# A change to a kernel

A Trainium2 kernel in Tile. Each change is traced through the code before it is run; then its result is given, and at the end why.

## The inputs

From the reference program:

~~~python
D_MODEL = 1024
BATCH = 1
SEQ = 512
DEPTH = 2
HEAD_DIM = 64
SB_HEADS = 6
RET_HEADS = 6
SB_WIDTH = SB_HEADS * HEAD_DIM
RET_WIDTH = RET_HEADS * HEAD_DIM
S5_WIDTH = D_MODEL - SB_WIDTH - RET_WIDTH
S5_GROUP_CH = 16
S5_GROUPS = S5_WIDTH // S5_GROUP_CH
S5_STATE = 64
D_MIX = SB_WIDTH + RET_WIDTH + S5_WIDTH
D_IN = 3 * SB_WIDTH + 4 * RET_WIDTH + S5_WIDTH
D_FF = ((8 * D_MODEL + 3 * 256 - 1) // (3 * 256)) * 256
CHUNK = 128
N_META = 16
PAD_FRONT = CHUNK - N_META
ROPE_BASE = 10000.0
RMS_EPS = 1e-6
kernel_name = "hymba_sb_retention_s5_hybrid"
_drawn_inputs = setup_inputs
def setup_inputs(seed: int = 0) -> dict:
    key = jax.random.key(seed)
    ks = jax.random.split(key, 24)
    f32 = jnp.float32
    def nrm(k, shape, scale):
        return scale * jax.random.normal(k, shape, f32)
    return {
        'x': nrm(ks[0], (BATCH, SEQ, D_MODEL), 1.0),
        'meta_tokens': nrm(ks[1], (N_META, D_MODEL), 1.0),
        'norm1_g': 1.0 + nrm(ks[2], (DEPTH, D_MODEL), 0.02),
        'w_in': nrm(ks[3], (DEPTH, D_MODEL, D_IN), D_MODEL ** -0.5),
        'sb_q_g': 1.0 + nrm(ks[4], (DEPTH, HEAD_DIM), 0.02),
        'sb_k_g': 1.0 + nrm(ks[5], (DEPTH, HEAD_DIM), 0.02),
        'ret_q_g': 1.0 + nrm(ks[6], (DEPTH, HEAD_DIM), 0.02),
        'ret_k_g': 1.0 + nrm(ks[7], (DEPTH, HEAD_DIM), 0.02),
        'ret_out_g': 1.0 + nrm(ks[8], (DEPTH, RET_WIDTH), 0.02),
        's5_lam_re': -0.5 + nrm(ks[9], (DEPTH, S5_GROUPS, S5_STATE), 0.01),
        's5_lam_im': math.pi * jnp.arange(S5_STATE, dtype=f32) + nrm(ks[10], (DEPTH, S5_GROUPS, S5_STATE), 0.01),
        's5_log_dt': jax.random.uniform(ks[11], (DEPTH, S5_GROUPS), f32, math.log(1e-3), math.log(1e-1)),
        's5_b_re': nrm(ks[12], (DEPTH, S5_GROUPS, S5_STATE, S5_GROUP_CH), (2 * S5_GROUP_CH) ** -0.5),
        's5_b_im': nrm(ks[13], (DEPTH, S5_GROUPS, S5_STATE, S5_GROUP_CH), (2 * S5_GROUP_CH) ** -0.5),
        's5_c_re': nrm(ks[14], (DEPTH, S5_GROUPS, S5_GROUP_CH, S5_STATE), (2 * S5_STATE) ** -0.5),
        's5_c_im': nrm(ks[15], (DEPTH, S5_GROUPS, S5_GROUP_CH, S5_STATE), (2 * S5_STATE) ** -0.5),
        's5_d': nrm(ks[16], (DEPTH, S5_WIDTH), 1.0),
        's5_w_glu': nrm(ks[17], (DEPTH, S5_WIDTH, S5_WIDTH), S5_WIDTH ** -0.5),
        'w_out': nrm(ks[18], (DEPTH, D_MIX, D_MODEL), D_MIX ** -0.5),
        'norm2_g': 1.0 + nrm(ks[19], (DEPTH, D_MODEL), 0.02),
        'w_gate': nrm(ks[20], (DEPTH, D_MODEL, D_FF), D_MODEL ** -0.5),
        'w_up': nrm(ks[21], (DEPTH, D_MODEL, D_FF), D_MODEL ** -0.5),
        'w_down': nrm(ks[22], (DEPTH, D_FF, D_MODEL), D_FF ** -0.5),
    }
def setup_inputs(seed=0):
    import zlib
    import numpy as np
    out = dict(_drawn_inputs(seed))
    spreads = {}
    factors = {'sb_q_g': 8.0,
     'sb_k_g': 8.0,
     'ret_q_g': 5.453,
     'ret_k_g': 5.286,
     'ret_out_g': 5.764,
     's5_lam_re': 64.0,
     's5_lam_im': 30.096,
     's5_log_dt': 31.4,
     's5_b_re': 43.872,
     's5_b_im': 43.472,
     's5_c_re': 42.568,
     's5_c_im': 42.696,
     'norm2_g': 2.967}
    for name, (base, spread) in spreads.items():
        noise = np.random.default_rng([zlib.crc32(name.encode()), seed]).standard_normal(out[name].shape)
        drawn = base * np.exp(spread * noise) if base else spread * noise
        out[name] = jnp.asarray(drawn.astype(out[name].dtype))
    for name, factor in factors.items():
        out[name] = (out[name] * factor).astype(out[name].dtype)
    return out
~~~

## The kernel

This version passes the check below. Parts that the changes do not touch are left out, as marked.

~~~python
import math
from contextlib import ExitStack
import concourse.bass as bass
import concourse.tile as tile
from concourse import mybir
from concourse._compat import with_exitstack
F32 = mybir.dt.float32
F32R = mybir.dt.float32r
BF16 = mybir.dt.bfloat16
AF = mybir.ActivationFunctionType
ALU = mybir.AluOpType
PSUM = bass.MemoryType.PSUM
P = 128
NM = 16
S = 512
T = NM + S
DM = 1024
KD = DM // P
DFF = 2816
NF = DFF // P
HALF = T // 2
NT_SLOTS = 55
TICKS = 6
LANES = 2
HOLD = (2, 1)
WENG = (1,)
HN = 'VV'
LEAD = 0
HOP = 150
DMA = 2500
SQ = 1
AHEAD = 3
EPS = 1e-6
Q = 4
NCH = T // Q
C_SQ, C_SK, C_SV, C_RQ, C_RK, C_RV, C_RG, C_U = 0, 384, 768, 1152, 1536, 1920, 2304, 2688
LAYERS = 2
OUT_PARTS = ((6, 7), (0, 1, 2), (3, 4, 5))
FF_PARTS = (8, 8, 6)
KT0 = [0, 128, 256, 384, 400]
G_A = [(0, 0, 272, 0), (1, 128, 272, 272), (2, 256, 272, 416)]
G_B1 = [(0, 272, 528, 0), (1, 272, 528, 256)]
G_B2 = [(2, 272, 528, 0), (3, 384, 528, 256), (4, 512, 528, 400)]
def width(g):
    return g[-1][3] + g[-1][2] - g[-1][1]
def proj_order():
    o = [("u", 0), ("u", 1)]
    for p in range(3):
        o += [("sq", p), ("sk", p), ("sv", p)]
    for p in range(3):
        o += [("rq", p), ("rk", p), ("rv", p), ("rg", p)]
    return o
def mlp_order():
    o, f0, late = [], 0, []
    for nf in FF_PARTS:
        for f in range(f0, f0 + nf):
            o += [("gate", f, f0, nf), ("up", f, f0, nf)]
            if f == f0:
                o += late
        late = [("down", m, f0, nf) for m in range(KD)]
        f0 += nf
    return o + late
COL = {"sq": C_SQ, "sk": C_SK, "sv": C_SV, "rq": C_RQ, "rk": C_RK, "rv": C_RV, "rg": C_RG, "u": C_U}
@with_exitstack
def hybrid_kernel(ctx, tc, A, out, dbg=None):
    nc = tc.nc
    busy = {"PE": 0.0, "V": 0.0, "SC": 0.0, "G": 0.0}
    now = [None]
    def spend(key, ns):
        t = now[0]
        start = max(busy[key], busy["PE"], t[1] if t else 0.0)
        busy[key] = start + ns
        if t:
            t[1] = start + ns + HOP
    class Timed:
        def __init__(self, eng, key, fixed, each):
            self.eng, self.key, self.fixed, self.each = eng, key, fixed, each
        def __getattr__(self, name):
            f = getattr(self.eng, name)
            def issue(*a, **k):
                o = k.get("out", a[0] if a else None)
                n = 1
                for d in o.shape[1:]:
                    n *= d
                spend(self.key, self.fixed + self.each * n)
                return f(*a, **k)
            return issue
    V = Timed(nc.vector, "V", 70, 1.05)
    SC = Timed(nc.scalar, "SC", 180, 0.7)
    G = Timed(nc.gpsimd, "G", 110, 2.1)
    def mm(out, lhsT, rhs, start, stop):
        n = out.shape[-1] / 2.4
        spend("PE", 2 * max(107.0, 2 * n) if rhs.dtype == F32 else max(107.0, n) + 3)
        nc.tensor.matmul(out, lhsT=lhsT, rhs=rhs, start=start, stop=stop)
    class TE:
        @staticmethod
        def transpose(*a):
            spend("PE", 110)
            nc.tensor.transpose(*a)
    cp = ctx.enter_context(tc.tile_pool(name="cp", bufs=1))
    hp = ctx.enter_context(tc.tile_pool(name="hp", bufs=1))
    tp = ctx.enter_context(tc.tile_pool(name="tp", bufs=NT_SLOTS))
    gp = ctx.enter_context(tc.tile_pool(name="gp", bufs=6))
    vp = ctx.enter_context(tc.tile_pool(name="vp", bufs=2))
    wr = ctx.enter_context(tc.tile_pool(name="wr", bufs=3))
    wh = ctx.enter_context(tc.tile_pool(name="wh", bufs=3))
    wl = ctx.enter_context(tc.tile_pool(name="wl", bufs=3))
    mx = ctx.enter_context(tc.tile_pool(name="mx", bufs=8, space=PSUM))
    nc.scalar.preload_act_table_set("natural_log_exp_and_others")
    uid = [0]
    def nm(s):
        uid[0] += 1
        return f"{s}_{uid[0]}"
    def tt(s="t"):
        return tp.tile([P, T], F32, tag="t", name=nm(s))
    def bank(s="b"):
        return mx.tile([P, 512], F32, tag="mx", name=nm(s))
    tasks = []
    def spawn(gen, at=0.0):
        tasks.append([gen, at, None])
    def tick(most=TICKS):
        done = 0
        for t in list(tasks):
            if done < most and t[1] <= busy["PE"] + LEAD and (t[2] is None or t[2]()):
                tasks.remove(t)
                now[0] = t
                try:
                    t[2] = next(t[0])
                    tasks.append(t)
                except StopIteration:
                    pass
                now[0] = None
                done += 1
        return done
    def drain(until=None):
        while tasks and not (until and until()):
            if not tick():
                later = [t[1] for t in tasks if t[2] is None or t[2]()]
                if not later:
                    raise RuntimeError("nothing can go on")
                busy["PE"] = max(busy["PE"], min(later) - LEAD)
    def R_(ap):
        return ap.bitcast(F32R)
    def dump(name, ap):
        if dbg is not None and name in dbg:
            nc.sync.dma_start(out=dbg[name], in_=ap)
    def const(shape, dt, name):
        return cp.tile(shape, dt, tag=name, name=name)
    ident = const([P, P], F32, "ident")
    G.memset(ident, 1.0)
    G.affine_select(out=ident, in_=ident, pattern=[[-1, P]], base=0, channel_multiplier=1,
                    compare_op=ALU.is_equal, fill=0.0)
    identb = const([P, P], BF16, "identb")
    V.tensor_copy(out=identb, in_=ident)
# ... lines 155 to 159 left out
        for j, q0, q1, o0 in g:
# ... lines 161 to 168 left out
    G.affine_select(out=keep, in_=keep, pattern=[[1, P]], base=0, channel_multiplier=-1,
                    compare_op=ALU.is_ge, fill=0.0)
    tri_f = tt("trif")
    G.memset(tri_f[:, :2 * P], -1.0)
    G.affine_select(out=tri_f[:, :P], in_=tri_f[:, :P], pattern=[[-1, P]], base=0, channel_multiplier=1,
                    compare_op=ALU.is_gt, fill=0.0)
    G.affine_select(out=tri_f[:, P:2 * P], in_=tri_f[:, P:2 * P], pattern=[[1, P]], base=0, channel_multiplier=-1,
                    compare_op=ALU.is_ge, fill=0.0)
    tri = const([P, P], F32R, "tri")
    V.tensor_copy(out=tri, in_=tri_f[:, :P])
    tric = const([P, P], F32R, "tric")
    V.tensor_copy(out=tric, in_=tri_f[:, P:2 * P])
# ... lines 181 to 185 left out
    V.tensor_copy(out=meanw, in_=tri_f[:, :P])
    blk = const([P, P], F32R, "blk")
    V.tensor_copy(out=blk, in_=tri_f[:, P:2 * P])
# ... lines 189 to 193 left out
    h = [hp.tile([P, T], F32, tag=f"h{k}", name=f"h{k}") for k in range(KD)]
    def wunit(src, kt, c, lo_eng, pieces=1):
        r = wr.tile([P, 1024], F32, tag="wr", name=nm("wr"))
        a = wh.tile([P, 1024], F32R, tag="wh", name=nm("wh"))
        b = wl.tile([P, 1024], F32R, tag="wl", name=nm("wl"))
# ... lines 199 to 207 left out
        SC.copy(out=a[:, :n], in_=r[:, :n])
# ... lines 209 to 211 left out
    for l in range(LAYERS):
        for i, (n, p) in enumerate(proj_order()):
            plan.append((A["w_in"][l, COL[n] // P + p], KD, P, G if plan and WENG[i % len(WENG)] else V))
        for ks in OUT_PARTS:
            for m in range(KD):
                plan.append((A["w_out"][l, m, :, ks[0]:ks[0] + len(ks), :], len(ks), P, G if m % 2 else V))
        for kind, i, f0, nf in mlp_order():
            if kind == "down":
# ... lines 220 to 223 left out
    def ahead(n=AHEAD):
        while len(ready) < min(used[0] + n, len(plan)):
            ready.append(wunit(*plan[len(ready)], pieces=1 if ready else 4))
    def weight():
        used[0] += 1
        ahead()
        w = ready[used[0] - 1]
        ready[used[0] - 1] = None
        return w
    def open_ps(nt, s="pj"):
        return [bank(s), bank(s)] if nt == T else [bank(s)]
    def spans(nt):
        return [(0, HALF), (HALF, HALF)] if nt == T else [(0, nt)]
    def mm3(ps, w, x, c0=0, nt=T, first=True, last=True, ticks=TICKS):
        a, b = w
        xh, xl = x
        kt = len(xh)
        for k in range(kt):
            if k:
                tick(ticks)
            for i, (wt, xt) in enumerate(((a, xh), (a, xl), (b, xh))):
                for p, (c, n) in zip(ps, spans(nt)):
                    mm(p[:, :n], lhsT=wt[:, k, :], rhs=xt[k][:, c0 + c:c0 + c + n],
                       start=first and k == 0 and i == 0, stop=last and k == kt - 1 and i == 2)
    def split(src, n=T, lo_eng=None):
        a, b = tt("hi"), tt("lo")
        SC.copy(out=R_(a[:, :n]), in_=src[:, :n])
        (lo_eng or V).tensor_tensor(out=R_(b[:, :n]), in0=src[:, :n], in1=a[:, :n], op=ALU.subtract)
        return R_(a), R_(b)
    def slow_split(src, n=T, lo_eng=None):
        a, b = tt("hi"), tt("lo")
        SC.copy(out=R_(a[:, :n]), in_=src[:, :n])
        yield
        (lo_eng or V).tensor_tensor(out=R_(b[:, :n]), in0=src[:, :n], in1=a[:, :n], op=ALU.subtract)
        yield
        return R_(a), R_(b)
    def rs_from(ps, dst, c0, n):
        SC.activation(dst[:, c0:c0 + n], ps, AF.Ln, bias=epsb)
    def rs_exp(dst):
        SC.activation(dst, dst, AF.Exp, scale=-0.5)
    class Norm:
        def __init__(self, l, gcol):
            self.xh, self.xl = [], []
            self.rr, self.col = tt("R"), gcol + 8 * l
            self.acc = [tt("acc"), tt("acc")]
        def parts(self, k):
            a, b = tt("xh"), tt("xl")
            g = cols[:, self.col + k:self.col + k + 1]
            SC.activation(R_(a), h[k], AF.Copy, scale=g)
            V.scalar_tensor_tensor(out=R_(b), in0=h[k], scalar=g, in1=a, op0=ALU.mult, op1=ALU.subtract)
            self.xh.append(R_(a))
            self.xl.append(R_(b))
        def square(self, k):
            a, e = self.acc[k % 2], (G, V)[k % 2]
            if k < 2:
                SC.activation(a, h[k], AF.Square)
            else:
                s = tt("sq")
                SC.activation(s, h[k], AF.Square)
                e.tensor_tensor(out=a, in0=a, in1=s, op=ALU.add)
        def finish(self):
            a, b = self.acc
            V.tensor_tensor(out=a, in0=a, in1=b, op=ALU.add)
            a, b = split(a)
            for i in range(2):
                ps = bank("nps")
                c = slice(HALF * i, HALF * i + HALF)
                mm(ps[:, :HALF], lhsT=meanw, rhs=a[:, c], start=True, stop=False)
                mm(ps[:, :HALF], lhsT=meanw, rhs=b[:, c], start=False, stop=True)
                rs_from(ps[:, :HALF], self.rr, HALF * i, HALF)
            rs_exp(self.rr)
        @property
        def x(self):
            return self.xh, self.xl
    def headnorm(t, gcol):
        s = tt("hsq")
        if HN[0] == 'A':
            SC.activation(s, t, AF.Square)
        else:
            (G if HN[0] == 'G' else V).tensor_tensor(out=s, in0=t, in1=t, op=ALU.mult)
        yield
        a, b = yield from slow_split(s, T, G if HN[1] == 'G' else V)
        pss = []
        for i in range(2):
            ps = bank("hps")
            c = slice(HALF * i, HALF * i + HALF)
            mm(ps[:, :HALF], lhsT=blk, rhs=a[:, c], start=True, stop=False)
            mm(ps[:, :HALF], lhsT=blk, rhs=b[:, c], start=False, stop=True)
            pss.append(ps)
        yield
        for i, ps in enumerate(pss):
            rs_from(ps[:, :HALF], s, HALF * i, HALF)
        rs_exp(s)
        yield
        V.scalar_tensor_tensor(out=t, in0=t, scalar=cols[:, gcol:gcol + 1], in1=s, op0=ALU.mult, op1=ALU.mult)
        yield
    def sigmoid(dst, src, scale):
        SC.activation(dst, src, AF.Exp, scale=-scale)
        SC.activation(dst, dst, AF.Ln, bias=oneb)
        SC.activation(dst, dst, AF.Exp, scale=-1.0)
    def s5_scalars():
        W = 16
        w = cp.tile([P, 13 * W], F32, tag="s5w", name="s5w")
        dt, x, th, kf, t1, t2, den, fr, fi, sn, cs, q2, pw = (w[:, W * i:W * i + W] for i in range(13))
        big = cp.tile([P, 25 * W], F32, tag="s5p", name="s5p")
        cu, su, mg, ar, ai = (big[:, 5 * W * i:5 * W * i + 5 * W] for i in range(5))
        e = V
        def mul(o, a, b):
            e.tensor_tensor(out=o, in0=a, in1=b, op=ALU.mult)
        def add(o, a, b):
            e.tensor_tensor(out=o, in0=a, in1=b, op=ALU.add)
        def sub(o, a, b):
            e.tensor_tensor(out=o, in0=a, in1=b, op=ALU.subtract)
        def aff(o, a, m, c):
            e.tensor_scalar(out=o, in0=a, scalar1=m, scalar2=c, op0=ALU.mult, op1=ALU.add)
# ... lines 339 to 344 left out
        MAGIC = 12582912.0
# ... lines 346 to 369 left out
        def cmul(o, a, b):
            mul(t1, m_(cu, a), m_(cu, b))
            mul(t2, m_(su, a), m_(su, b))
            sub(m_(cu, o), t1, t2)
            mul(t1, m_(cu, a), m_(su, b))
            mul(t2, m_(su, a), m_(cu, b))
            add(m_(su, o), t1, t2)
            mul(m_(mg, o), m_(mg, a), m_(mg, b))
# ... lines 378 to 385 left out
        V.reciprocal(out=den, in_=den)
# ... lines 387 to 397 left out
    def s5_params(l, engines, scal, par):
        cur = [engines[0]]
        def mul(o, a, b):
            cur[0].tensor_tensor(out=o, in0=a, in1=b, op=ALU.mult)
        def add(o, a, b):
            cur[0].tensor_tensor(out=o, in0=a, in1=b, op=ALU.add)
        def sub(o, a, b):
            cur[0].tensor_tensor(out=o, in0=a, in1=b, op=ALU.subtract)
        def use(i):
            cur[0] = engines[i]
            return xs[2 * i], xs[2 * i + 1]
# ... lines 409 to 415 left out
        def v3(a):
            return a.rearrange("p (t c) -> p t c", c=16)
        def bc(a):
            return a.rearrange("p (t o) -> p t o", o=1).to_broadcast([P, 8, 16])
# ... lines 420 to 428 left out
        def powers(m0, n):
            return (t.rearrange("p (m l t) -> p l t m", l=LAYERS, t=8)[:, l, :, m0:m0 + n, None].to_broadcast([P, 8, n, 16])
                    for t in (ar, ai))
        def wide(a, n):
            return a[:, :, None, :].to_broadcast([P, 8, n, 16])
        def v4(a, n):
            return a[:, :P * n].rearrange("p (t m c) -> p t m c", m=n, c=16)
        we = {}
        pr, pi = powers(0, Q)
        for ri in range(2):
# ... lines 439 to 445 left out
            for q in range(2):
                r = slice(64 * q, 64 * q + 64)
                for hf in range(2):
                    o = ws[hf][r, :512].rearrange("p (m c) -> p m c", c=32)[:, :, 16 * q:16 * q + 16]
                    a, b = (x[r, 256 * hf:256 * hf + 256].rearrange("p (m c) -> p m c", c=16) for x in (x1, x2))
                    (add if ri else sub)(o, a, b)
            yield
            for hf in range(2):
                ps = bank("wps")
                for t in range(4):
                    TE.transpose(ps[:, P * t:P * t + P], ws[hf][:, P * t:P * t + P], ident)
                we[ri, hf] = tt("we")
                SC.copy(out=we[ri, hf][:, :512], in_=ps)
        c_r, c_i = v3(braw[:, 2 * P:3 * P]), v3(braw[:, 3 * P:4 * P])
        gg = {}
        for hf in range(2):
            for ri in range(2):
                gg[ri, hf] = gp.tile([P, 640], F32, tag="g", name=nm("gg"))
                G.memset(gg[ri, hf], 0.0)
        for ri in range(2):
            pr, pi = powers(0, 5)
            cur[0] = engines[ri]
            x1, x2 = (gp.tile([P, 640], F32, tag="g", name=nm("gx")) for _ in range(2))
# ... lines 469 to 482 left out
        for ri, src in ((0, bbr), (1, bbi)):
# ... lines 484 to 488 left out
        yield
        tz = {}
        for hf in range(2):
            ps = bank("kps")
            for t in range(4):
                for ri in range(2):
                    mm(ps[0:32, P * t:P * t + P], lhsT=bbd[ri][:, 32 * (4 * hf + t):32 * (4 * hf + t) + 32],
                       rhs=gg[ri, hf][:, 160 * t:160 * t + P], start=ri == 0, stop=ri == 1)
            tz[hf] = tt("tz")
            G.memset(tz[hf], 0.0)
            pv = ps.rearrange("p (t c) -> p t c", c=P)
            for j in range(Q):
                o = tz[hf][96 - 32 * j:128 - 32 * j, :512].rearrange("p (t c) -> p t c", c=P)[:, :, 32 * j:P]
                V.tensor_copy(out=o, in_=pv[0:32, :, 0:P - 32 * j])
        yield
        ph = {}
        for hf in range(2):
            use(hf)
# ... lines 507 to 510 left out
            st = cp.tile([P, 16], F32, tag=f"st{hf}", name=nm("st"))
# ... lines 512 to 536 left out
        rho = cp.tile([P, 8], F32, tag="rho", name=nm("rho"))
        cur[0].tensor_copy(out=rho, in_=m_(mg, 4))
        par.append((we, gg, tz, ph, rho))
    def s5_mix(l, u, par, ys):
        we, gg, tz, ph, rho = par
        n3 = lambda t: t.rearrange("p (t n) -> p t n", n=NCH)
        for hf in range(2):
# ... lines 544 to 551 left out
            pr, pi = ph[hf]
            fr, fi, y1, y2 = tt("fr"), tt("fi"), tt("y1"), tt("y2")
            for b in range(2):
                es = []
                for ri in range(2):
                    ps = bank("es")
                    for t in range(2):
                        mm(ps[:, NCH * t:NCH * t + NCH], lhsT=we[ri, hf][:, P * (2 * b + t):P * (2 * b + t) + P],
# ... lines 560 to 566 left out
                V.tensor_tensor(out=fi[:, c], in0=ei, in1=pr[:, c], op=ALU.mult)
                V.tensor_tensor(out=y2[:, c], in0=er, in1=pi[:, c], op=ALU.mult)
                yield
                G.tensor_tensor(out=fr[:, c], in0=fr[:, c], in1=y1[:, c], op=ALU.add)
                G.tensor_tensor(out=fi[:, c], in0=fi[:, c], in1=y2[:, c], op=ALU.subtract)
            yield
            for t in range(4):
# ... lines 574 to 587 left out
            yield
            y = tt("ysm")
            for b in range(2):
                ps = bank("yps")
                for t in range(2):
                    o, tq = NCH * t, 2 * b + t
                    mm(ps[:, o:o + NCH], lhsT=tz[hf][:, P * tq:P * tq + P], rhs=n3(uc)[:, tq, :], start=True, stop=False)
# ... lines 595 to 604 left out
                            scalar=cols[32 * tq:32 * tq + 32, 86 + 2 * l + hf:87 + 2 * l + hf],
                            in1=ps[32 * i:32 * i + 32, NCH * t:NCH * t + NCH], op0=ALU.mult, op1=ALU.add)
                    yield
            dump(f"ys{l}{hf}", y)
            y3 = tt("y3")
            SC.activation(y3, y, AF.Square)
            yield
            G.tensor_scalar(out=y3, in0=y3, scalar1=0.044715, scalar2=1.0, op0=ALU.mult, op1=ALU.add)
            yield
            V.tensor_tensor(out=y3, in0=y3, in1=y, op=ALU.mult)
            V.tensor_scalar(out=y3, in0=y3, scalar1=-25.0, scalar2=None, op0=ALU.max)
            yield
            sigmoid(y3, y3, 2.0 * math.sqrt(2.0 / math.pi))
# ... lines 618 to 621 left out
    def s5_glu(l, ys, res):
# ... lines 623 to 627 left out
        for y in ys:
            x.append((yield from slow_split(y)))
        xh, xl = [a for a, _ in x], [b for _, b in x]
        for m in range(2):
            ps = open_ps(T)
            mm3(ps, tuple(a[:, :, P * m:P * m + P] for a in w), (xh, xl), ticks=0)
            yield
            g = tt("glu")
            for p, (c, n) in zip(ps, spans(T)):
                V.tensor_scalar(out=g[:, c:c + n], in0=p[:, :n], scalar1=-40.0, scalar2=None, op0=ALU.max)
            yield
            sigmoid(g, g, 1.0)
            yield
            V.tensor_tensor(out=g, in0=g, in1=ys[m], op=ALU.mult)
            res.append(g)
            yield
    def sb_group(q, k, r, g, gi, js, where, hl, ws):
        n = width(g)
        zp = bank("z")
        m = masks.get(n)
        if m is not None:
            mm(zp[:, :n], lhsT=identb, rhs=m, start=True, stop=False)
        for j, q0, q1, o0 in g:
            mm(zp[:, o0:o0 + q1 - q0], lhsT=k[r, KT0[j]:KT0[j] + P], rhs=q[r, q0:q1],
               start=m is None, stop=m is None or j == g[-1][0])
        yield
        z = zp[:, :n]
        e = tt("e")
        SC.activation(e[:, :n], z, AF.Abs)
        SC.activation(e[:, :n], e[:, :n], AF.Exp, scale=-1.0)
        SC.activation(e[:, :n], e[:, :n], AF.Ln, bias=oneb)
        yield
        s, m_ = tt("sp"), tt("mz")
        V.scalar_tensor_tensor(out=s[:, :n], in0=z, scalar=0.0, in1=e[:, :n], op0=ALU.max, op1=ALU.add)
        V.scalar_tensor_tensor(out=m_[:, :n], in0=z, scalar=0.0, in1=e[:, :n], op0=ALU.min, op1=ALU.subtract)
        yield lambda: all(j + 1 in where or j + 1 not in js or j + 1 in [t[0] for t in g] for j, *_ in g)
        for j, q0, q1, o0 in reversed(g):
            where[j] = (s, gi, o0, q0)
            if j + 1 in where:
                s1, _, o1, p0 = where[j + 1]
                c = slice(o0 + max(q0, p0) - q0, o0 + q1 - q0)
                V.tensor_tensor(out=s[:, c], in0=s[:, c], in1=s1[:, o1 + max(q0, p0) - p0:o1 + q1 - p0], op=ALU.add)
        yield
        hl[gi] = yield from slow_split(s, n, G)
        yield lambda: all(where[j + 1][1] in hl for j, *_ in g if j + 1 in js)
        sps = bank("s")
        mm(sps[:, :n], lhsT=tri, rhs=hl[gi][0][:, :n], start=True, stop=False)
        for j, q0, q1, o0 in g:
            if j + 1 in js:
                _, g1, o1, p0 = where[j + 1]
                for part in range(2):
                    mm(sps[:, o0 + max(q0, p0) - q0:o0 + q1 - q0], lhsT=tric,
                       rhs=hl[g1][part][:, o1 + max(q0, p0) - p0:o1 + q1 - p0], start=False, stop=False)
        mm(sps[:, :n], lhsT=tri, rhs=hl[gi][1][:, :n], start=False, stop=True)
        yield
        V.tensor_tensor(out=m_[:, :n], in0=m_[:, :n], in1=sps[:, :n], op=ALU.add)
        yield
        SC.activation(m_[:, :n], m_[:, :n], AF.Exp)
        ws[gi] = yield from slow_split(m_, n, G)
    def sb_head(q, k, v, hh, o):
        r = slice(64 * hh, 64 * hh + 64)
        for groups in ((G_A,), (G_B2, G_B1)):
            where, hl, ws = {}, {}, {}
            js = [t[0] for g in groups for t in g]
            for gi, g in enumerate(groups):
                spawn(sb_group(q, k, r, g, gi, js, where, hl, ws))
                yield
            yield lambda: len(ws) == len(groups)
            av = bank("av")
            todo = sorted(((gi, t) for gi, g in enumerate(groups) for t in g), key=lambda x: x[1][0])
            qa, qb = todo[0][1][1], todo[0][1][2]
            for i, (gi, (j, q0, q1, o0)) in enumerate(todo):
                for part in range(2):
                    mm(av[:, q0 - qa:q1 - qa], lhsT=v[:, j, hh, :], rhs=ws[gi][part][:, o0:o0 + q1 - q0],
                       start=i == 0 and part == 0, stop=i == len(todo) - 1 and part == 1)
            yield
            lo = tt("avl")
            SC.copy(out=lo[0:64, :qb - qa], in_=av[64:128, :qb - qa])
            yield
            V.tensor_tensor(out=o[r, qa:qb], in0=lo[0:64, :qb - qa], in1=av[0:64, :qb - qa], op=ALU.add)
            yield
    def vparts(vt):
        v = vp.tile([P, 1280], F32R, tag="v", name=nm("v"))
        v4 = v.rearrange("p (j h c) -> p j h c", h=2, c=P)
        for j0, nj in ((0, 4), (4, 1)):
            ps = bank("vps")
            for j in range(nj):
                TE.transpose(ps[:, P * j:P * j + P], vt[:, KT0[j0 + j]:KT0[j0 + j] + P], ident)
            yield
            pv = ps[:, :P * nj].rearrange("p (j h d) -> p j h d", h=2, d=64)
            for hh in range(2):
                SC.copy(out=v4[:, j0:j0 + nj, hh, 0:64], in_=pv[:, :, hh, :])
            yield
            for hh in range(2):
                V.tensor_tensor(out=v4[:, j0:j0 + nj, hh, 64:128], in0=pv[:, :, hh, :],
                                in1=v4[:, j0:j0 + nj, hh, 0:64].bitcast(F32), op=ALU.subtract)
            yield
        return v4
    def rotate(t, p, which):
        c, s, sw, m1 = tt("rc"), tt("rs"), tt("rsw"), tt("rm")
        nc.sync.dma_start(out=c, in_=A["rope"][which, p, 0])
        nc.sync.dma_start(out=s, in_=A["rope"][which, p, 1])
        for b in range(4):
            nc.sync.dma_start(out=sw[32 * b:32 * b + 32, :], in_=t[32 * (b ^ 1):32 * (b ^ 1) + 32, :])
        now[0][1] += DMA
        G.tensor_tensor(out=m1, in0=t, in1=c, op=ALU.mult)
        yield
        V.tensor_tensor(out=sw, in0=sw, in1=s, op=ALU.mult)
        V.tensor_tensor(out=m1, in0=m1, in1=sw, op=ALU.add)
        yield
        return m1
    def ret_pair(l, p, q, k, vt, gate, res):
        v = gp.tile([P, 640], F32, tag="g", name=nm("rv"))
        kt = tt("kt")
        ps = bank("rvp")
        for j in range(4):
            TE.transpose(ps[:, P * j:P * j + P], vt[:, P * j:P * j + P], ident)
        yield
        ps3 = bank("ktp")
        for j in range(4):
            TE.transpose(ps3[:, P * j:P * j + P], k[:, P * j:P * j + P], ident)
        SC.copy(out=v[:, :512], in_=ps)
        yield
        ps2 = bank("rvp")
        TE.transpose(ps2[:NM, :P], vt[:, 512:528], ident)
        SC.copy(out=kt[:, :512], in_=ps3)
        yield
        SC.copy(out=v[:NM, 512:640], in_=ps2[:NM, :P])
        yield
        st = tt("st")
        G.memset(st, 0.0)
        ps = bank("kv")
        for j in range(4):
            mm(ps[:, P * j:P * j + P], lhsT=kt[:, P * j:P * j + P], rhs=v[:, P * j:P * j + P], start=True, stop=True)
        yield
        for hh in range(2):
# ... lines 764 to 767 left out
            for hh in range(2):
                r, c = slice(64 * hh, 64 * hh + 64), P * j + 64 * hh
                V.tensor_tensor(out=st[r, c:c + 64], in0=st[r, c - P:c - P + 64], in1=ps[r, c:c + 64], op=ALU.add)
        scs = []
        for hh in range(2):
            r = slice(64 * hh, 64 * hh + 64)
            sc = tt("sc")
            ps, ps2 = bank("sc"), bank("sc")
            for j in range(4):
                mm(ps[:, P * j:P * j + P], lhsT=k[r, P * j:P * j + P], rhs=q[r, P * j:P * j + P], start=True, stop=True)
            mm(ps2[:NM, :NM], lhsT=k[r, 512:528], rhs=q[r, 512:528], start=True, stop=True)
            yield
            V.tensor_tensor(out=sc[:, :512].rearrange("p (j c) -> p j c", c=P), in0=ps.rearrange("p (j c) -> p j c", c=P),
                            in1=keep[:, None, :].to_broadcast([P, 4, P]), op=ALU.mult)
            V.tensor_tensor(out=sc[:NM, 512:528], in0=ps2[:NM, :NM], in1=keep[:NM, :NM], op=ALU.mult)
            scs.append(sc)
            yield
        op, op2 = bank("ro"), bank("ro")
        for j in range(5):
            n = P if j < 4 else NM
            d = op[:, P * j:P * j + n] if j < 4 else op2[:, :n]
            for hh in range(2):
                r = slice(64 * hh, 64 * hh + 64)
# ... lines 791 to 796 left out
        o = tt("o")
        SC.copy(out=o[:, :512], in_=op)
        SC.copy(out=o[:, 512:528], in_=op2[:, :NM])
        yield
        yield from headnorm(o, 80 + 3 * l + p)
        yield lambda: gate() is not None
        rg = gate()
        s = tt("sg")
        V.tensor_scalar(out=s, in0=rg, scalar1=-40.0, scalar2=None, op0=ALU.max)
# ... lines 806 to 808 left out
        G.tensor_tensor(out=s, in0=s, in1=rg, op=ALU.mult)
        yield
        V.tensor_tensor(out=o, in0=o, in1=s, op=ALU.mult)
# ... lines 812 to 814 left out
    def load_h(k):
        nc.sync.dma_start(out=h[k], in_=A["h0"][k])
        if k == 0:
            nc.sync.dma_start(out=cols, in_=A["cols"])
            ahead(1)
        elif k == 4:
            ahead(2)
# ... lines 822 to 826 left out
        G.tensor_scalar(out=cols[:, i:i + 2], in0=cols[:, i:i + 2], scalar1=0.125, scalar2=None, op0=ALU.mult)
# ... lines 828 to 830 left out
    def first_params():
        yield
        scal.extend(s5_scalars())
        yield
        yield from s5_params(0, (V, G), scal, par)
    scal = []
    spawn(first_params())
    for l in range(LAYERS):
        got = {}
        mix = [None] * 8
        def proj(n, p):
            w = weight()
            ps = open_ps(T)
            mm3(ps, w, nrm.x, ticks=TICKS)
            return ps
        def scaled(n, ps):
            t = tt(n)
            for b, (c, m) in zip(ps, spans(T)):
                V.tensor_tensor(out=t[:, c:c + m], in0=b[:, :m], in1=nrm.rr[:, c:c + m], op=ALU.mult)
            return t
        def after(n, p, t, l=l, got=got):
            yield
            if n in ("sq", "sk"):
                yield from headnorm(t, (90 if n == "sq" else 92) + l)
            elif n in ("rq", "rk"):
                yield from headnorm(t, (94 if n == "rq" else 96) + l)
                t = yield from rotate(t, p, 0 if n == "rq" else 1)
            elif n == "sv":
                yield lambda: p < 2 or (("done", p - 2, 0) in got and ("done", p - 2, 1) in got)
                t = yield from vparts(t)
            got[n, p] = t
        def sb_lane(hh, l=l, got=got, mix=mix):
            for p in range(3):
                yield lambda: all((n, p) in got for n in ("sq", "sk", "sv"))
                if ("sbo", p) not in got:
                    got["sbo", p] = tt("sbo")
                yield from sb_head(got["sq", p], got["sk", p], got["sv", p], hh, got["sbo", p])
                got["done", p, hh] = True
                if ("done", p, 1 - hh) in got:
                    dump(f"sb{l}{p}", got["sbo", p])
                    mix[p] = yield from slow_split(got["sbo", p])
        def ret_lane(l=l, got=got, mix=mix):
            for p in range(3):
                yield lambda: all((n, p) in got for n in ("rq", "rk", "rv"))
                res = []
                yield from ret_pair(l, p, got["rq", p], got["rk", p], got["rv", p], lambda: got.get(("rg", p)), res)
                mix[3 + p] = yield from slow_split(res[0])
        def s5_lane(l=l, got=got, mix=mix, par=par):
            yield lambda: ("u", 1) in got and bool(par)
            ys, so = [], []
            yield from s5_mix(l, [got["u", 0], got["u", 1]], par[0], ys)
            yield from s5_glu(l, ys, so)
            dump(f"so{l}", so[0])
            for i in range(2):
                mix[6 + i] = yield from slow_split(so[i])
# ... lines 886 to 889 left out
        held = []
# ... lines 891 to 900 left out
        def into_h(m, ps):
            for p, (c, n) in zip(ps, spans(nt)):
                d = h[m][:, c0 + c:c0 + c + n]
                V.tensor_tensor(out=d, in0=d, in1=p[:, :n], op=ALU.add)
        for ks in OUT_PARTS:
            drain(lambda: all(mix[k] is not None for k in ks))
            for m in range(KD):
                w = weight()
                ps = open_ps(nt)
                mm3(ps, w, ([mix[k][0] for k in ks], [mix[k][1] for k in ks]), c0, nt)
                into_h(m, ps)
                if ks is OUT_PARTS[-1]:
                    nrm.parts(m)
                    if SQ:
                        nrm.square(m)
                tick()
            if ks is OUT_PARTS[-2]:
                nrm = Norm(l, 64)
        drain()
        dump(f"h{l}a", h[0])
# ... lines 921 to 928 left out
        for n, (kind, i, f0, nf) in enumerate(mlp_order()):
# ... lines 930 to 949 left out
                    V.tensor_tensor(out=t[:, c:c + m], in0=p[:, :m], in1=rr[:, c0 + c:c0 + c + m], op=ALU.mult)
            s = tt("si")[:, :nt]
            SC.activation(s, a[:, :nt], AF.Exp, scale=-1.0)
            G.tensor_scalar(out=s, in0=s, scalar1=1e18, scalar2=None, op0=ALU.min)
            SC.activation(s, s, AF.Ln, bias=oneb)
            SC.activation(s, s, AF.Exp, scale=-1.0)
            G.tensor_tensor(out=b[:, :nt], in0=a[:, :nt], in1=b[:, :nt], op=ALU.mult)
# ... lines 957 to 962 left out
_INS = ['x', 'meta_tokens', 'norm1_g', 'w_in', 'sb_q_g', 'sb_k_g', 'ret_q_g', 'ret_k_g', 'ret_out_g',
        's5_lam_re', 's5_lam_im', 's5_log_dt', 's5_b_re', 's5_b_im', 's5_c_re', 's5_c_im', 's5_d', 's5_w_glu',
        'w_out', 'norm2_g', 'w_gate', 'w_up', 'w_down']
_OUTS = [((KD, P, S), 'float32')]
# ... lines 967 to 983 left out
def layout(inputs):
# ... lines 985 to 987 left out
    L = LAYERS
    def blocks(w):
        l, r, n = w.shape
        return c(w.reshape(l, r // P, P, n // P, P).transpose(0, 3, 2, 1, 4))
    def states(x):
        return x.reshape(2, 8, 2, 64, 16).transpose(0, 2, 3, 1, 4).reshape(2, P, P)
    rows = [np.repeat(a["s5_log_dt"].reshape(16, 2), 64, axis=1), a["s5_lam_re"].reshape(16, P), a["s5_lam_im"].reshape(16, P),
            a["norm1_g"].reshape(16, P), a["norm2_g"].reshape(16, P), a["ret_out_g"].reshape(6, P), a["s5_d"].reshape(4, P)]
    rows += [np.tile(a[n], (1, 2)) for n in ("sb_q_g", "sb_k_g", "ret_q_g", "ret_k_g")]
# ... lines 997 to 1006 left out
def kernel(**inputs):
# ... lines 1008 to 1014 left out
    for name, a in layout(inputs).items():
        arrays[f"in_{name}_dram"] = a
        args[name] = nc.dram_tensor(f"in_{name}_dram", a.shape, _mybir.dt.from_np(a.dtype), kind="ExternalInput").ap()
    outs = []
    for i, (shape, dtype) in enumerate(_OUTS):
        dt = _mybir.dt.from_np(_np.dtype(dtype))
        outs.append(nc.dram_tensor(f"out_{i}_dram", shape, dt, kind="ExternalOutput").ap())
# ... lines 1022 to 1025 left out
def unlay(o):
    import numpy as np
    return np.ascontiguousarray(np.asarray(o).reshape(DM, S).T)[None]
~~~

## The check

Each version is built for the chip and then run in the instruction-level simulator with its race detector on. The run must end, and the outputs must be finite and agree with the reference within bounds. A version can fail by a data race, a semaphore race, a deadlock, NaN or inf, wrong values, a read of memory that it has not written, or a refusal by the build. The simulator fills memory that was never written with NaN and refuses most reads of bytes that still belong to an earlier tile. Tile gives a tile its slot at its first write; tiles of one tag take their slots in the order in which the code first writes them, while other ready work may be reordered; a deadlock over slots is found when the kernel is built.

## Change 1, to the kernel above

~~~diff
--- before.py
+++ after.py
@@ -26,8 +26,11 @@
 WENG = (1,)
 HN = 'VV'
 LEAD = 0
-HOP = 150
+HOP = 100
 DMA = 2500
+BANKS = 4
+SBO = 1
+SBW = 0
 SQ = 1
 AHEAD = 3
 EPS = 1e-6
@@ -35,7 +38,7 @@
 NCH = T // Q
 C_SQ, C_SK, C_SV, C_RQ, C_RK, C_RV, C_RG, C_U = 0, 384, 768, 1152, 1536, 1920, 2304, 2688
 LAYERS = 2
-OUT_PARTS = ((6, 7), (0, 1, 2), (3, 4, 5))
+OUT_PARTS = (((6, 7), (0, 1, 2), (3, 4, 5)), ((6, 7), (0, 1, 2), (3, 4, 5)))
 FF_PARTS = (8, 8, 6)
 KT0 = [0, 128, 256, 384, 400]
 G_A = [(0, 0, 272, 0), (1, 128, 272, 272), (2, 256, 272, 416)]
@@ -68,10 +71,13 @@
     now = [None]
     def spend(key, ns):
         t = now[0]
-        start = max(busy[key], busy["PE"], t[1] if t else 0.0)
+        start = max(busy[key], busy["PE"])
+        if t:
+            if key != t[3]:
+                t[3], t[4] = key, t[1]
+            start = max(start, t[4])
+            t[1] = max(t[1], start + ns + HOP)
         busy[key] = start + ns
-        if t:
-            t[1] = start + ns + HOP
     class Timed:
         def __init__(self, eng, key, fixed, each):
             self.eng, self.key, self.fixed, self.each = eng, key, fixed, each
@@ -117,13 +123,21 @@
         return mx.tile([P, 512], F32, tag="mx", name=nm(s))
     tasks = []
     def spawn(gen, at=0.0):
-        tasks.append([gen, at, None])
+        tasks.append([gen, at, None, None, 0.0])
+    held = [0]
+    def banks(n):
+        if held[0] + n > BANKS:
+            yield lambda: held[0] + n <= BANKS
+        held[0] += n
+    def freed(n):
+        held[0] -= n
     def tick(most=TICKS):
         done = 0
         for t in list(tasks):
             if done < most and t[1] <= busy["PE"] + LEAD and (t[2] is None or t[2]()):
                 tasks.remove(t)
                 now[0] = t
+                t[3] = None
                 try:
                     t[2] = next(t[0])
                     tasks.append(t)
@@ -212,7 +226,7 @@
     for l in range(LAYERS):
         for i, (n, p) in enumerate(proj_order()):
             plan.append((A["w_in"][l, COL[n] // P + p], KD, P, G if plan and WENG[i % len(WENG)] else V))
-        for ks in OUT_PARTS:
+        for ks in OUT_PARTS[l]:
             for m in range(KD):
                 plan.append((A["w_out"][l, m, :, ks[0]:ks[0] + len(ks), :], len(ks), P, G if m % 2 else V))
         for kind, i, f0, nf in mlp_order():
@@ -239,12 +253,11 @@
         xh, xl = x
         kt = len(xh)
         for k in range(kt):
-            if k:
-                tick(ticks)
             for i, (wt, xt) in enumerate(((a, xh), (a, xl), (b, xh))):
                 for p, (c, n) in zip(ps, spans(nt)):
                     mm(p[:, :n], lhsT=wt[:, k, :], rhs=xt[k][:, c0 + c:c0 + c + n],
                        start=first and k == 0 and i == 0, stop=last and k == kt - 1 and i == 2)
+                tick(ticks)
     def split(src, n=T, lo_eng=None):
         a, b = tt("hi"), tt("lo")
         SC.copy(out=R_(a[:, :n]), in_=src[:, :n])
@@ -303,6 +316,7 @@
             (G if HN[0] == 'G' else V).tensor_tensor(out=s, in0=t, in1=t, op=ALU.mult)
         yield
         a, b = yield from slow_split(s, T, G if HN[1] == 'G' else V)
+        yield from banks(2)
         pss = []
         for i in range(2):
             ps = bank("hps")
@@ -315,6 +329,7 @@
             rs_from(ps[:, :HALF], s, HALF * i, HALF)
         rs_exp(s)
         yield
+        freed(2)
         V.scalar_tensor_tensor(out=t, in0=t, scalar=cols[:, gcol:gcol + 1], in1=s, op0=ALU.mult, op1=ALU.mult)
         yield
     def sigmoid(dst, src, scale):
@@ -451,11 +466,15 @@
                     (add if ri else sub)(o, a, b)
             yield
             for hf in range(2):
+                yield from banks(1)
                 ps = bank("wps")
                 for t in range(4):
                     TE.transpose(ps[:, P * t:P * t + P], ws[hf][:, P * t:P * t + P], ident)
+                yield
                 we[ri, hf] = tt("we")
                 SC.copy(out=we[ri, hf][:, :512], in_=ps)
+                yield
+                freed(1)
         c_r, c_i = v3(braw[:, 2 * P:3 * P]), v3(braw[:, 3 * P:4 * P])
         gg = {}
         for hf in range(2):
@@ -489,6 +508,7 @@
         yield
         tz = {}
         for hf in range(2):
+            yield from banks(1)
             ps = bank("kps")
             for t in range(4):
                 for ri in range(2):
@@ -496,11 +516,13 @@
                        rhs=gg[ri, hf][:, 160 * t:160 * t + P], start=ri == 0, stop=ri == 1)
             tz[hf] = tt("tz")
             G.memset(tz[hf], 0.0)
+            yield
             pv = ps.rearrange("p (t c) -> p t c", c=P)
             for j in range(Q):
                 o = tz[hf][96 - 32 * j:128 - 32 * j, :512].rearrange("p (t c) -> p t c", c=P)[:, :, 32 * j:P]
                 V.tensor_copy(out=o, in_=pv[0:32, :, 0:P - 32 * j])
-        yield
+            yield
+            freed(1)
         ph = {}
         for hf in range(2):
             use(hf)
@@ -552,6 +574,7 @@
             pr, pi = ph[hf]
             fr, fi, y1, y2 = tt("fr"), tt("fi"), tt("y1"), tt("y2")
             for b in range(2):
+                yield from banks(2)
                 es = []
                 for ri in range(2):
                     ps = bank("es")
@@ -567,6 +590,7 @@
                 V.tensor_tensor(out=fi[:, c], in0=ei, in1=pr[:, c], op=ALU.mult)
                 V.tensor_tensor(out=y2[:, c], in0=er, in1=pi[:, c], op=ALU.mult)
                 yield
+                freed(2)
                 G.tensor_tensor(out=fr[:, c], in0=fr[:, c], in1=y1[:, c], op=ALU.add)
                 G.tensor_tensor(out=fi[:, c], in0=fi[:, c], in1=y2[:, c], op=ALU.subtract)
             yield
@@ -588,6 +612,7 @@
             yield
             y = tt("ysm")
             for b in range(2):
+                yield from banks(1)
                 ps = bank("yps")
                 for t in range(2):
                     o, tq = NCH * t, 2 * b + t
@@ -605,6 +630,7 @@
                             scalar=cols[32 * tq:32 * tq + 32, 86 + 2 * l + hf:87 + 2 * l + hf],
                             in1=ps[32 * i:32 * i + 32, NCH * t:NCH * t + NCH], op0=ALU.mult, op1=ALU.add)
                     yield
+                freed(1)
             dump(f"ys{l}{hf}", y)
             y3 = tt("y3")
             SC.activation(y3, y, AF.Square)
@@ -629,6 +655,7 @@
             x.append((yield from slow_split(y)))
         xh, xl = [a for a, _ in x], [b for _, b in x]
         for m in range(2):
+            yield from banks(2)
             ps = open_ps(T)
             mm3(ps, tuple(a[:, :, P * m:P * m + P] for a in w), (xh, xl), ticks=0)
             yield
@@ -636,6 +663,7 @@
             for p, (c, n) in zip(ps, spans(T)):
                 V.tensor_scalar(out=g[:, c:c + n], in0=p[:, :n], scalar1=-40.0, scalar2=None, op0=ALU.max)
             yield
+            freed(2)
             sigmoid(g, g, 1.0)
             yield
             V.tensor_tensor(out=g, in0=g, in1=ys[m], op=ALU.mult)
@@ -643,6 +671,7 @@
             yield
     def sb_group(q, k, r, g, gi, js, where, hl, ws):
         n = width(g)
+        yield from banks(1)
         zp = bank("z")
         m = masks.get(n)
         if m is not None:
@@ -660,6 +689,8 @@
         s, m_ = tt("sp"), tt("mz")
         V.scalar_tensor_tensor(out=s[:, :n], in0=z, scalar=0.0, in1=e[:, :n], op0=ALU.max, op1=ALU.add)
         V.scalar_tensor_tensor(out=m_[:, :n], in0=z, scalar=0.0, in1=e[:, :n], op0=ALU.min, op1=ALU.subtract)
+        yield
+        freed(1)
         yield lambda: all(j + 1 in where or j + 1 not in js or j + 1 in [t[0] for t in g] for j, *_ in g)
         for j, q0, q1, o0 in reversed(g):
             where[j] = (s, gi, o0, q0)
@@ -670,6 +701,7 @@
         yield
         hl[gi] = yield from slow_split(s, n, G)
         yield lambda: all(where[j + 1][1] in hl for j, *_ in g if j + 1 in js)
+        yield from banks(1)
         sps = bank("s")
         mm(sps[:, :n], lhsT=tri, rhs=hl[gi][0][:, :n], start=True, stop=False)
         for j, q0, q1, o0 in g:
@@ -682,34 +714,47 @@
         yield
         V.tensor_tensor(out=m_[:, :n], in0=m_[:, :n], in1=sps[:, :n], op=ALU.add)
         yield
+        freed(1)
         SC.activation(m_[:, :n], m_[:, :n], AF.Exp)
         ws[gi] = yield from slow_split(m_, n, G)
     def sb_head(q, k, v, hh, o):
         r = slice(64 * hh, 64 * hh + 64)
-        for groups in ((G_A,), (G_B2, G_B1)):
+        def weights(groups):
             where, hl, ws = {}, {}, {}
             js = [t[0] for g in groups for t in g]
             for gi, g in enumerate(groups):
-                spawn(sb_group(q, k, r, g, gi, js, where, hl, ws))
-                yield
+                spawn(sb_group(q, k, r, g, gi, js, where, hl, ws), now[0][1])
+            return ws
+        sets = ((G_A,), (G_B2, G_B1)) if SBO else ((G_B2, G_B1), (G_A,))
+        all_ws = [weights(sets[0])]
+        for i, groups in enumerate(sets):
+            ws = all_ws[i]
+            if SBW:
+                yield lambda: len(ws) == len(groups)
+            if i == 0:
+                all_ws.append(weights(sets[1]))
             yield lambda: len(ws) == len(groups)
+            yield from banks(1)
             av = bank("av")
             todo = sorted(((gi, t) for gi, g in enumerate(groups) for t in g), key=lambda x: x[1][0])
             qa, qb = todo[0][1][1], todo[0][1][2]
-            for i, (gi, (j, q0, q1, o0)) in enumerate(todo):
+            for n, (gi, (j, q0, q1, o0)) in enumerate(todo):
                 for part in range(2):
                     mm(av[:, q0 - qa:q1 - qa], lhsT=v[:, j, hh, :], rhs=ws[gi][part][:, o0:o0 + q1 - q0],
-                       start=i == 0 and part == 0, stop=i == len(todo) - 1 and part == 1)
+                       start=n == 0 and part == 0, stop=n == len(todo) - 1 and part == 1)
+            ws.clear()
             yield
             lo = tt("avl")
             SC.copy(out=lo[0:64, :qb - qa], in_=av[64:128, :qb - qa])
             yield
             V.tensor_tensor(out=o[r, qa:qb], in0=lo[0:64, :qb - qa], in1=av[0:64, :qb - qa], op=ALU.add)
             yield
+            freed(1)
     def vparts(vt):
         v = vp.tile([P, 1280], F32R, tag="v", name=nm("v"))
         v4 = v.rearrange("p (j h c) -> p j h c", h=2, c=P)
         for j0, nj in ((0, 4), (4, 1)):
+            yield from banks(1)
             ps = bank("vps")
             for j in range(nj):
                 TE.transpose(ps[:, P * j:P * j + P], vt[:, KT0[j0 + j]:KT0[j0 + j] + P], ident)
@@ -722,6 +767,7 @@
                 V.tensor_tensor(out=v4[:, j0:j0 + nj, hh, 64:128], in0=pv[:, :, hh, :],
                                 in1=v4[:, j0:j0 + nj, hh, 0:64].bitcast(F32), op=ALU.subtract)
             yield
+            freed(1)
         return v4
     def rotate(t, p, which):
         c, s, sw, m1 = tt("rc"), tt("rs"), tt("rsw"), tt("rm")
@@ -739,23 +785,25 @@
     def ret_pair(l, p, q, k, vt, gate, res):
         v = gp.tile([P, 640], F32, tag="g", name=nm("rv"))
         kt = tt("kt")
-        ps = bank("rvp")
-        for j in range(4):
-            TE.transpose(ps[:, P * j:P * j + P], vt[:, P * j:P * j + P], ident)
-        yield
-        ps3 = bank("ktp")
-        for j in range(4):
-            TE.transpose(ps3[:, P * j:P * j + P], k[:, P * j:P * j + P], ident)
-        SC.copy(out=v[:, :512], in_=ps)
-        yield
-        ps2 = bank("rvp")
-        TE.transpose(ps2[:NM, :P], vt[:, 512:528], ident)
-        SC.copy(out=kt[:, :512], in_=ps3)
-        yield
-        SC.copy(out=v[:NM, 512:640], in_=ps2[:NM, :P])
-        yield
+        for src, dst in ((vt, v), (k, kt)):
+            yield from banks(1)
+            ps = bank("rtp")
+            for j in range(4):
+                TE.transpose(ps[:, P * j:P * j + P], src[:, P * j:P * j + P], ident)
+            yield
+            SC.copy(out=dst[:, :512], in_=ps)
+            yield
+            freed(1)
+        yield from banks(1)
+        ps = bank("rtp")
+        TE.transpose(ps[:NM, :P], vt[:, 512:528], ident)
+        yield
+        SC.copy(out=v[:NM, 512:640], in_=ps[:NM, :P])
+        yield
+        freed(1)
         st = tt("st")
         G.memset(st, 0.0)
+        yield from banks(1)
         ps = bank("kv")
         for j in range(4):
             mm(ps[:, P * j:P * j + P], lhsT=kt[:, P * j:P * j + P], rhs=v[:, P * j:P * j + P], start=True, stop=True)
@@ -768,10 +816,13 @@
             for hh in range(2):
                 r, c = slice(64 * hh, 64 * hh + 64), P * j + 64 * hh
                 V.tensor_tensor(out=st[r, c:c + 64], in0=st[r, c - P:c - P + 64], in1=ps[r, c:c + 64], op=ALU.add)
+        yield
+        freed(1)
         scs = []
         for hh in range(2):
             r = slice(64 * hh, 64 * hh + 64)
             sc = tt("sc")
+            yield from banks(2)
             ps, ps2 = bank("sc"), bank("sc")
             for j in range(4):
                 mm(ps[:, P * j:P * j + P], lhsT=k[r, P * j:P * j + P], rhs=q[r, P * j:P * j + P], start=True, stop=True)
@@ -782,6 +833,8 @@
             V.tensor_tensor(out=sc[:NM, 512:528], in0=ps2[:NM, :NM], in1=keep[:NM, :NM], op=ALU.mult)
             scs.append(sc)
             yield
+            freed(2)
+        yield from banks(2)
         op, op2 = bank("ro"), bank("ro")
         for j in range(5):
             n = P if j < 4 else NM
@@ -798,6 +851,7 @@
         SC.copy(out=o[:, :512], in_=op)
         SC.copy(out=o[:, 512:528], in_=op2[:, :NM])
         yield
+        freed(2)
         yield from headnorm(o, 80 + 3 * l + p)
         yield lambda: gate() is not None
         rg = gate()
@@ -902,19 +956,19 @@
             for p, (c, n) in zip(ps, spans(nt)):
                 d = h[m][:, c0 + c:c0 + c + n]
                 V.tensor_tensor(out=d, in0=d, in1=p[:, :n], op=ALU.add)
-        for ks in OUT_PARTS:
+        for ks in OUT_PARTS[l]:
             drain(lambda: all(mix[k] is not None for k in ks))
             for m in range(KD):
                 w = weight()
                 ps = open_ps(nt)
                 mm3(ps, w, ([mix[k][0] for k in ks], [mix[k][1] for k in ks]), c0, nt)
                 into_h(m, ps)
-                if ks is OUT_PARTS[-1]:
+                if ks is OUT_PARTS[l][-1]:
                     nrm.parts(m)
                     if SQ:
                         nrm.square(m)
                 tick()
-            if ks is OUT_PARTS[-2]:
+            if ks is OUT_PARTS[l][-2]:
                 nrm = Norm(l, 64)
         drain()
         dump(f"h{l}a", h[0])
~~~

### Trace

1. The hunks in order.
   - Constants: `HOP` becomes 100, and `BANKS = 4`, `SBO = 1`, `SBW = 0` are added.
   - `OUT_PARTS` becomes one tuple of parts per layer; the weight plan and the output loop index it with `[l]`.
   - `spend` keeps two more fields per task, `t[3]` and `t[4]`.
   - `spawn` makes five-field tasks; `held = [0]`, `banks(n)` and `freed(n)` count PSUM banks of tag "mx"; `tick` resets `t[3]`.
   - `mm3` ticks after each of the three weight/operand passes of each k.
   - `headnorm`, `s5_params`, `s5_mix`, `s5_glu`, `sb_group`, `sb_head`, `vparts` and `ret_pair` take `banks(n)` before a PSUM tile and call `freed(n)` afterwards, with extra yields.
   - `sb_head` spawns both group sets early, renames the inner loop index to `n`, and clears `ws`.
   - `ret_pair` turns its transposes into a loop over `(vt, v), (k, kt)`.

2. Task fields. `tasks.append([gen, at, None, None, 0.0])` has indices 0 to 4. `spend` reads `t[3]` and `t[4]`. On a first instruction `key != t[3]` holds, so `t[4]` takes `t[1]`. Is there another place that builds a task? The printed code builds one only in `spawn`, and `rotate` still changes only `now[0][1]`. This part closes.

3. `OUT_PARTS[l]`. For l = 0 and l = 1 the parts are (6, 7), (0, 1, 2), (3, 4, 5), so the plan's order is the former one. Do the identity tests still select one part each? `ks is OUT_PARTS[l][-1]` compares `ks`, taken from that tuple, with its last element; (3, 4, 5) differs in content from the others. `OUT_PARTS[l][-2]` is (0, 1, 2), so `nrm = Norm(l, 64)` precedes the parts of the last group. It closes.

4. `mm3`'s new tick. For KD = 8 there are 24 passes, each followed by `tick(ticks)`. `s5_glu` passes `ticks=0`, so `done < most` is false and nothing nests there. The accumulation flags are unchanged: start only at k = 0, i = 0; stop only at k = kt - 1, i = 2. Other tasks' matmuls between passes go to other tiles, which are other banks, so `first_mm` elsewhere does not clear this group's bits (the Trainium skill, PSUM page: the zero region is the output's bank).

5. The bank budget. Tag "mx" has 8 slots. Tasks may hold 4 by count, and the main stream opens two per `open_ps(T)`. Task-side, `banks(2)` in `headnorm` is matched by `freed(2)` after `rs_exp` and a yield; `sb_group` takes one for `zp`, frees it, then takes one for `sps`. No task holds one grant while requesting another: `sb_head` requests "av" only after its groups fill `ws`, and `ret_pair` frees 2 before each next request. On the count alone a circular wait among tasks does not appear.

6. The check inside `banks`. A lambda can be true at selection, and the code after it runs in the same `next`, so no other task alters the count between `t[2]()` and `held[0] += n`. With the count at 3, `banks(2)` waits for 2 or fewer. This closes as long as `held` is the one-element list with an integer.

7. Does `held` remain that list? `banks` and `freed` assign only an element, so `held` inside them is a free variable: they read the variable `held` of `hybrid_kernel` at the time of the call. Definition: `held = [0]`, at four spaces in `hybrid_kernel`. The kernel also prints, after `s5_lane` and before `into_h`, the line `held = []`, at eight spaces.

8. Which scope has that second line? The statements at eight spaces around it, `got = {}`, `mix = [None] * 8`, `def proj(n, p)`, `def into_h(m, ps)` and `for ks in OUT_PARTS[l]:`, are the body of `for l in range(LAYERS):`, itself at four spaces in `hybrid_kernel`. A Python `for` opens no scope. So `held = []` rebinds the very variable that `banks` and `freed` close over. No hunk touches that line: between the `ret_pair` hunk at 798 and the one at 902 the diff has nothing.

9. What does the list hold afterwards? Right after the line it is empty, and `held[0] + n` raises IndexError. Lines 891 to 900, which may append to it, are left out. For the counter to survive, the list would have to have an integer at index 0 placed there by that pre-existing code; the printed code gives no line that does so, and the list's fresh empty value is no counter. A stored tuple or tile would raise TypeError on `+ n`.

10. Is a `banks` call certain after the rebinding? In layer 0, each "sq", "sk", "rq" and "rk" projection goes through `after`, which runs `yield from headnorm(...)`, which now has `yield from banks(2)`. They need `got["u", 1]` and projections traced by `mm3` in the layer's body; `sb_lane` waits for `("sq", p) in got`, and the output parts drain on `mix` being filled. So `headnorm` runs inside this layer, after `held = []`, before `mix[0]` exists. Earlier still, `first_params` may reach `banks(1)` in `s5_params`. No route to a finished trace avoids the calls.

11. Is the error swallowed? `tick` wraps `next(t[0])` in `except StopIteration` only, and an IndexError or TypeError from inside the generator passes through it, through `mm3` or `drain`, and out of `hybrid_kernel`. It is a failure while the kernel is being traced, before any simulation.

12. Remaining places. In `sb_head`, `n` replaces `i` in the inner loop, so `all_ws[i]` keeps its meaning; `lo` and `av` are unchanged. `ws.clear()` comes after the matmuls that read it, and `yield lambda: len(ws) == len(groups)` is evaluated for the next `ws` after reassignment. `spawn(..., now[0][1])` runs inside a task, so `now[0]` is set. In `ret_pair`, `v[:, :512]` and `kt[:, :512]` are written before `kv` reads them, and `ps[:NM, :P]` is written by the transpose of `vt[:, 512:528]` before its copy. PSUM is read by the scalar engine, which is legal.

13. Weighing. Steps 2 to 6 and 12 close on their lines. The name collision of steps 7 to 11 is met on every schedule, because it occurs in Python at trace time: the bank counter is replaced by the layer loop's own list. The other candidate, a slot deadlock from main tiles alongside four task banks, would need a trace that completes, so it comes later. The forecast is that the build stops with an exception in `banks` or `freed`, which belongs with refusals by the build.

Verdict before the run: the build refuses it (chance of passing: 5 in 100).

### Result

The version was refused by the build.

~~~text
IndexError: list index out of range
  line 142, in tick: t[2] = next(t[0])
  line 914, in after: t = yield from vparts(t)
  line 757, in vparts: yield from banks(1)
  line 129, in banks: if held[0] + n > BANKS:
~~~

## Trying a fix

Steps 7 to 11 found this fault: the IndexError at line 129, `held[0] + n`, reached from `vparts` at line 757, is `banks` indexing the list rebound by `held = []`. A repair must give the counter its own name in both helpers.

~~~diff
--- before.py
+++ after.py
@@ -125,11 +125,11 @@
     def spawn(gen, at=0.0):
         tasks.append([gen, at, None, None, 0.0])
-    held = [0]
+    banks_in_use = [0]
     def banks(n):
-        if held[0] + n > BANKS:
-            yield lambda: held[0] + n <= BANKS
-        held[0] += n
+        if banks_in_use[0] + n > BANKS:
+            yield lambda: banks_in_use[0] + n <= BANKS
+        banks_in_use[0] += n
     def freed(n):
-        held[0] -= n
+        banks_in_use[0] -= n
     def tick(most=TICKS):
         done = 0
~~~

The counter survives the layer loop, so every printed grant meets its `freed` on one integer, and `held = []` keeps its former meaning. What the exception hid is now reached: four task banks beside the main stream's pairs in 8 slots, and `sb_head` starting both group sets early, which may keep more of the 55 "t" slots live. A slot deadlock is the main risk; no printed count settles it, yet passing looks likelier. Chance of passing: 72 in 100.

The patched version deadlocked.

~~~text
DeadlockException: Deadlock detected!
Tile rho_971_5886 (needed by I-5887, InstTensorCopy from kernel.py::92) is waiting for a slot of tag 'rho' of pool 'cp' (bufs=1); all of that tag's slots are held by rho_440_2616.
Tile lo_499_2929 (needed by I-2954, InstTensorTensor from kernel.py::92) is waiting for a slot of tag 't' of pool 'tp' (bufs=55); all of that tag's slots are held by R_2_144, fi_491_2903, fr_490_2902, hi_283_1712, hi_420_2498, hi_478_2848, hi_498_2928, hi_501_2940, hi_504_2951, hsq_472_2815, hsq_495_2914, hsq_500_2931, lo_284_1713, lo_421_2499, lo_479_2849, mz_445_2650, mz_448_2667, mz_457_2698, o_482_2879, phi_271_1654, phi_356_2135, phr_270_1653, phr_355_2134, rg_322_1956, rg_449_2670, rk_484_2889, rm_407_2423, rm_430_2557, rq_458_2742, rv_410_2451, sbo_345_2099, tz_240_1501, tz_253_1577, u_ [cut]
[cut]
~~~

### A second try, on top of the first

The first fault is gone, and one that it hid shows. `lo_499_2929`, of a split, finds all 55 slots of "t" taken; the holder list is cut. Held are `rg_322`, `rg_449`, `rm_407`, `rm_430`, `rv_410`, `rq_458` and `rk_484`: retention inputs pile up because the main stream projects without waiting for the lanes. `hsq`, `hi` and `mz` tiles of started tasks stand beside them. The likely trigger is `banks`, which delays lanes, with `sb_head` now starting three groups at once. `rho_971` likely only waits for layer 0 behind this. A repair must bound live tiles. More slots would only guess at free SBUF, so `proj` waits for earlier results, and `SBW = 1` starts the second set after the first set's weights.

~~~diff
--- before.py
+++ after.py
@@ -31,5 +31,5 @@
 BANKS = 4
 SBO = 1
-SBW = 0
+SBW = 1
 SQ = 1
 AHEAD = 3
@@ -894,4 +894,7 @@
         mix = [None] * 8
         def proj(n, p):
+            need = {"sq": p - 2, "rq": p, "rk": p + 2 if p else -1}.get(n, -1)
+            if need >= 0:
+                drain(lambda: mix[need] is not None)
             w = weight()
             ps = open_ps(T)
~~~

Retention inputs of a later pair no longer gather behind an unfinished one, and each `sb_head` has at most two groups in flight beside one finished pair of weights. The awaited results need only projections several places back, so `drain` should reach them. The risks are left-out lines that spawn a lane late, which would raise "nothing can go on", and the S5 tiles, still live beside both lanes, which may again exceed 55. Passing is somewhat likelier than not. Chance of passing: 57 in 100.

The patched version passed the check.

The run confirms the pair of faults: renaming ended the IndexError, and the waits ended the deadlock in the check (not run on a chip). They give up overlap: `sb_head` starts its second set only after the first set's weights, though still before its `av` result, and `proj` holds back the main stream. No hunk was tested alone, so some of this order may be more than the deadlock needed. The forecast errs twice: `"rk": p + 2` still lets the next pair's "rq" in, and ("rg", p - 1) is two places back. The pile-up rests partly on left-out lines; capping live groups is another place.

## Why change 1 failed

One rule decides the refusal, and a second decides the deadlock that it hid. By Python scoping, from the code, a `for` body opens no scope, so an assignment there rebinds the variable that nested helpers read at each call. Before the change no printed helper read that name.

The second rule is Tile's: tiles of one tag are first written in code order, so the code must not need more of them alive at once than the tag has slots. Formerly `sb_head` spawned its second set only after the first set's `av` result, which kept fewer tiles alive, and the old pacing fitted the slots. The change let both sets start together and paced the tasks anew, which the trace did not count. The run after the renaming shows the shortage; which of these lines tipped it was not isolated.

On a chip. The build refuses this version, so no program exists and nothing reaches a chip.

The trace in hindsight. The forecast was right. Steps 7 and 8 decided it; step 11 correctly carried the exception out of `tick`.

Step 10 has a false part: it says that the projections "need `got["u", 1]`". Only `s5_lane` waits on that among the printed lines; `after` yields and enters `headnorm` directly. Its route through `headnorm` is not the one that failed first, though the collision is the same.

Step 9 rested on left-out lines; the message shows the list empty at the failing call.

Step 5 says that `ret_pair` frees 2 before each next request; its transposes and its "kv" tile take and free one bank each, though its conclusion that no grant is held while another is asked for stands.

Step 13 looked for a later slot deadlock among the banks. The run after the first try met one over the tag "t" instead, a count that step 12 did not make when it passed the early spawning in `sb_head`. The patched version passed with `BANKS = 4` unchanged.

To carry over. When a change adds a closure-shared variable to a long Python kernel function, search the whole function, loop bodies included, for other assignments to that name, because a `for` body rebinds the variable that the helpers read. When it also starts work earlier, count the live tiles of every tag, not only the banks.
